# A change to a kernel

A Trainium2 kernel in Tile for eight cores. Each change is traced through the code before it is run; then its result is given, and at the end why.

## The inputs

From the reference program:

~~~python
D_MODEL = 1024
BATCH = 1
SEQ = 1024
DEPTH = 1
HEAD_DIM = 64
A_Q_HEADS = 8
A_KV_HEADS = 2
B_HEADS = 8
D_MIX = (A_Q_HEADS + B_HEADS) * HEAD_DIM
A_Q_W = A_Q_HEADS * HEAD_DIM
A_KV_W = A_KV_HEADS * HEAD_DIM
B_W = B_HEADS * HEAD_DIM
D_IN = A_Q_W + 2 * A_KV_W + 3 * B_W
WINDOW = 128
BLOCK = 128
ROT_DIMS = HEAD_DIM // 4
ROPE_THETA = 500000.0
GRID_W = 64
NA_ROWS_MAX = 8
NA_COLS = 16
N_EXPERTS = 32
TOP_K = 4
D_FF = 1024
SWIGLU_LIMIT = 7.0
SWIGLU_ALPHA = 1.702
MOE_BLOCK = 128
EPS = 1e-5
NEG = -1e30
kernel_name = "hybrid_swa_natten_moe_adaln"
_first_inputs = setup_float32
_narrow_inputs = setup_float32
_drawn_inputs = setup_float32
def setup_float32(seed: int = 0) -> dict:
    key = jax.random.key(0)
    ks = jax.random.split(key, 20)
    f32 = jnp.float32
    nrm = lambda k, shape, sc: jax.random.normal(k, shape, f32) * sc
    return {
        "x": nrm(ks[0], (BATCH, SEQ, D_MODEL), 1.0),
        "c": nrm(ks[1], (BATCH, D_MODEL), 1.0),
        "w_ada": nrm(ks[2], (DEPTH, D_MODEL, 6 * D_MODEL), D_MODEL ** -0.5),
        "b_ada": nrm(ks[3], (DEPTH, 6 * D_MODEL), 0.02),
        "w_in": nrm(ks[4], (DEPTH, D_MODEL, D_IN), D_MODEL ** -0.5),
        "sink": nrm(ks[5], (DEPTH, A_Q_HEADS), 1.0),
        "rpb": nrm(ks[6], (DEPTH, B_HEADS, 2 * NA_ROWS_MAX - 1, 2 * NA_COLS - 1), 0.5),
        "g_out_a": 1.0 + nrm(ks[7], (DEPTH, A_Q_W), 0.02),
        "g_out_b": 1.0 + nrm(ks[8], (DEPTH, B_W), 0.02),
        "w_out": nrm(ks[9], (DEPTH, D_MIX, D_MODEL), D_MIX ** -0.5),
        "w_router": nrm(ks[10], (DEPTH, D_MODEL, N_EXPERTS), D_MODEL ** -0.5),
        "b_router": nrm(ks[11], (DEPTH, N_EXPERTS), 0.01),
        "w_gate_up": nrm(ks[12], (DEPTH, N_EXPERTS, D_MODEL, 2 * D_FF), D_MODEL ** -0.5),
        "b_gate_up": nrm(ks[13], (DEPTH, N_EXPERTS, 2 * D_FF), 0.01),
        "w_down": nrm(ks[14], (DEPTH, N_EXPERTS, D_FF, D_MODEL), D_FF ** -0.5),
        "b_down": nrm(ks[15], (DEPTH, N_EXPERTS, D_MODEL), 0.01),
        "g_final": 1.0 + nrm(ks[16], (D_MODEL,), 0.02),
    }
def setup_float32(seed=0):
    import zlib
    import numpy as np
    out = dict(_first_inputs(seed))
    spreads = {}
    factors = {}
    for name, (base, spread) in spreads.items():
        noise = np.random.default_rng([zlib.crc32(name.encode()), seed]).standard_normal(out[name].shape)
        drawn = base * np.exp(spread * noise) if base else spread * noise
        out[name] = __import__('jax').numpy.asarray(drawn.astype(out[name].dtype))
    for name, factor in factors.items():
        out[name] = (out[name] * factor).astype(out[name].dtype)
    return out
def setup_float32(seed=0):
    out = dict(_narrow_inputs(seed))
    wider = {'sink': 6.69,
     'g_out_a': 3.14,
     'g_out_b': 3.15,
     'b_gate_up': 12.0,
     'b_down': 12.0,
     'g_final': 3.26}
    for name, times in wider.items():
        mean = out[name].mean()
        out[name] = (mean + times * (out[name] - mean)).astype(out[name].dtype)
    return out
def setup_float32(seed=0):
    import zlib
    import numpy as np
    out = dict(_drawn_inputs(seed))
    spreads = {}
    factors = {}
    for name, (base, spread) in spreads.items():
        noise = np.random.default_rng([zlib.crc32(name.encode()), seed]).standard_normal(out[name].shape)
        drawn = base * np.exp(spread * noise) if base else spread * noise
        out[name] = __import__('jax').numpy.asarray(drawn.astype(out[name].dtype))
    for name, factor in factors.items():
        out[name] = (out[name] * factor).astype(out[name].dtype)
    return out
def setup_inputs():
    return {k: jnp.asarray(v).astype(jnp.bfloat16) for k, v in setup_float32(0).items()}
~~~

## The kernel

This version passes the check below. Parts that the changes do not touch are left out, as marked.

~~~python
import numpy as np
import ml_dtypes
import concourse.bass as bass
import concourse.tile as tile
from concourse import mybir
from concourse.kernels.custom_comms.mesh import tile_mesh_allgather_device, tile_mesh_alltoall_device
BF = mybir.dt.bfloat16
F32 = mybir.dt.float32
ALU = mybir.AluOpType
ACTF = mybir.ActivationFunctionType
AX = mybir.AxisListType
RG = [list(range(8))]
NEG = -1e30
P = 128
def input_shard_spec():
    return {
        "w_gate_up": (None, ("core_a", "core_b"), None, None),
        "b_gate_up": (None, ("core_a", "core_b"), None),
        "w_down": (None, ("core_a", "core_b"), None, None),
    }
FP16 = mybir.dt.float16
I32 = mybir.dt.int32
U32 = mybir.dt.uint32
ET = mybir.EngineType
def consts_np():
    pos = np.arange(1024, dtype=np.float32)
    inv = (np.float32(500000.0) ** (-np.arange(0, 16, 2, dtype=np.float32) / np.float32(16))).astype(np.float32)
    ang = pos[:, None] * inv[None, :]
    cs, sn = np.cos(ang).astype(np.float32), np.sin(ang).astype(np.float32)
    rope = np.concatenate([cs, cs, -sn, sn], axis=1).reshape(8, 128, 32).transpose(1, 0, 2).reshape(128, 256)
    q = np.arange(128)[:, None]
    k = np.arange(128)[None, :]
    maskA = np.zeros((128, 384), np.float32)
    maskA[:, 0:128] = np.where(k >= q, 0, NEG)
    maskA[:, 256:384] = np.where(k <= q, 0, NEG)
    qq = np.arange(64)
    cst = np.clip(qq - 8, 0, 48)
    D = np.zeros((32, 64, 64), np.float32)
    for kk in range(64):
        for qv in range(64):
            if cst[qv] <= kk < cst[qv] + 16:
                D[kk - qv + 15, kk, qv] = 1.0
            else:
                D[31, kk, qv] = 1.0
    ident = np.eye(128, dtype=np.float32)
    U = (q < k).astype(np.float32)
    tokid = (np.arange(8)[None, :] * 128 + np.arange(128)[:, None]).astype(np.float32)
    f32pack = np.concatenate([ident, rope], axis=1)
    bfpack = np.concatenate([ident, U, maskA], axis=1).astype(ml_dtypes.bfloat16)
    slot = tokid.copy()
    trash = 1024 + np.arange(128, dtype=np.float32)[:, None]
    iota16 = np.tile(np.arange(16, dtype=np.float32), (128, 1))
    iota64 = np.tile(np.arange(64, dtype=np.float32), (128, 1))
    rpack = np.concatenate([tokid, trash, iota16, iota64], axis=1)
    R = np.zeros((32, 2, 8, 128), np.float32)
    for qv in range(128):
        R[qv % 16, 0, qv // 16, qv] = 1.0
        R[16 + qv % 16, 1, qv // 16, qv] = 1.0
    return (np.ascontiguousarray(f32pack), np.ascontiguousarray(bfpack),
            np.ascontiguousarray(D.reshape(32, 4096).astype(ml_dtypes.bfloat16)),
            np.ascontiguousarray(rpack), np.ascontiguousarray(rpack.astype(np.float16)), np.ascontiguousarray(R.reshape(32, 2048).astype(np.float16)))
class K:
    pass
def rsq(nc, wp, s, out, x, scale, eps, n):
    y = wp.tile([P, n], F32, name="nry", tag=f"nry{n}")
    nc.gpsimd.tensor_scalar(out=y[:], in0=x, scalar1=scale, scalar2=eps, op0=ALU.mult, op1=ALU.add)
    nc.gpsimd.tensor_tensor(out=out, in0=y[:], in1=s.mhalf[:, 0:n], op=ALU.pow)
def colrow(nc, s, out, col, n):
    for h in range(0, n, 4):
        gp = s.ps.tile([P, 4, P], F32, name="gp", tag="mm")
        for j in range(h, h + 4):
            nc.tensor.matmul(gp[:, j - h, :], lhsT=col[:, j:j + 1].to_broadcast([P, P]), rhs=s.identf, start=True, stop=True)
        nc.scalar.copy(out=out[:, h * P:(h + 4) * P], in_=gp[:].rearrange("p a b -> p (a b)"))
def phase_attention(tc, ins, s):
    nc = tc.nc
    cp, wp, ps, big = s.cp, s.wa, s.ps, s.big
    pid = s.pid
    ld, ld2 = nc.sync, nc.scalar
    f32p, bfp, Dt, rpk, rpk16, Rk = consts_np()
    wada = big.tile([P, 8, 6, P], BF, name="wada")
    hT = big.tile([P, 8, 1024], BF, name="hT")
    wqkv = big.tile([P, 8, 384], BF, name="wqkv")
    wq2 = big.tile([P, 8, 384], BF, name="wq2")
    qkv = big.tile([P, 8, 384], BF, name="qkv")
    qkT = big.tile([P, 2, 1024], BF, name="qkT")
    T2b = big.tile([P, 960], BF, name="T2b")
    T2s = big.tile([P, 576], BF, name="T2s")
    SbA = [big.tile([P, 385], F32, name=f"SbA{i}") for i in range(3)]
    rowb = big.tile([P, 384], F32, name="rowb")
    o = [big.tile([P, 8, 64], BF, name=f"o{i}") for i in range(2)]
    Dm = big.tile([P, 4096], BF, name="Dm")
    c8 = cp.tile([8, P], BF, name="c8")
    ld2.dma_start(out=c8[:], in_=ins["c"][0, :].rearrange("(a p) -> a p", p=P))
    cf_t = nc.inline_tensor(f32p, name="cf_tab")
    cf = cp.tile([P, 128], F32, name="cf")
    ld2.dma_start(out=cf[:], in_=cf_t[:, 0:128])
    cb_t = nc.inline_tensor(bfp, name="cb_tab")
    cb = cp.tile([P, 256], BF, name="cb")
    maskA = big.tile([P, 384], BF, name="maskA")
    ld2.dma_start(out=cb[:], in_=cb_t[:, 0:256])
    bada = cp.tile([48, P], BF, name="bada")
    ld2.dma_start(out=bada[:], in_=ins["b_ada"][0, :].rearrange("(a p) -> a p", p=P))
    ct = wp.tile([8, P], F32, name="ct")
    nc.scalar.activation(out=ct[:], in_=c8[:], func=ACTF.Exp, scale=-1.0)
    chain = []
    def paced(d, lag):
        if len(chain) >= lag:
            tc.add_manual_dep(d.ins, chain[-lag].ins.name, mybir.DependencyInfo(mybir.DependencyClass.Sync, mybir.DependencyReason.DATA), reason="pace")
        chain.append(d)
    wa_v = ins["w_ada"][0].rearrange("(k p) (s c) -> p k s c", p=P, s=6)
    def load_ada(sec):
        paced(ld.dma_start(out=wada[:, :, sec, :], in_=wa_v[:, :, sec, bass.ds(pid * P, P)]), 3)
    for sec in range(2):
        load_ada(sec)
    orx = [big.tile([P, 8, 64], BF, name=f"orx{i}") for i in range(2)]
    xts = []
    xtt = [big.tile([P, 2, 1024], BF, name=f"xt{j}", tag=f"xt{j}") for j in range(4)]
    xts = [xtt[j // 2][:, j % 2, :] for j in range(8)]
    def load_x(j):
        paced(ld.dma_start(out=xts[j], in_=ins["x"][0, j * P:(j + 1) * P, :]), 4)
    load_x(0)
    load_x(1)
    win = ins["w_in"]
    kvh = pid // 4
    offs = [pid * 64, pid * 64 + 768, kvh * 64 + 512, pid * 64 + 1280, kvh * 64 + 640, pid * 64 + 1792]
    for g, o_ in enumerate(offs):
        paced(ld.dma_start(out=wqkv[:, :, g * 64:(g + 1) * 64], in_=win[0, :, bass.ds(o_, 64)].rearrange("(k p) n -> p k n", p=P)), 4)
    for j in range(2, 5):
        load_x(j)
    rcf = big.tile([P, 256], F32, name="rcf")
    paced(ld.dma_start(out=rcf[:], in_=cf_t[:, 128:384]), 4)
    paced(ld.dma_start(out=maskA[:], in_=cb_t[:, 256:640]), 4)
    rpbT = cp.tile([32, 15], BF, name="rpbT")
    nc.vector.memset(rpbT[:], NEG)
    with nc.allow_non_contiguous_dma(reason="tiny"):
        ld.dma_start(out=rpbT[0:31, :], in_=ins["rpb"][0, bass.ds(pid, 1), :, :].rearrange("a o m -> m (a o)"))
    paced(ld.dma_start(out=Dm[0:32, :], in_=nc.inline_tensor(Dt, name="d_tab")[:]), 4)
    for j in range(5, 8):
        load_x(j)
    sinkb = cp.tile([P, 1], BF, name="sinkb")
    ld.dma_start(out=sinkb[:], in_=ins["sink"][0:1, bass.ds(pid, 1)].to_broadcast([P, 1]))
    gouts = cp.tile([8, P], BF, name="gouts")
    ld.dma_start(out=gouts[0:4, :], in_=ins["g_out_a"][0, :].rearrange("(a p) -> a p", p=P))
    ld.dma_start(out=gouts[4:8, :], in_=ins["g_out_b"][0, :].rearrange("(a p) -> a p", p=P))
    for sec in range(2, 6):
        load_ada(sec)
    wo = big.tile([P, 8, 1024], BF, name="wo")
    for k in range(4):
        paced(ld.dma_start(out=wo[:, 2 * k:2 * k + 2, :], in_=ins["w_out"][0, 256 * k:256 * k + 256, :].rearrange("(r p) n -> p r n", p=P)), 3)
    xown = big.tile([P, 1024], BF, name="xown")
    paced(ld.dma_start(out=xown[:], in_=ins["x"][0, bass.ds(pid * P, P), :]), 3)
    wr_bf = big.tile([P, 8, 32], BF, name="wr_bf")
    paced(ld.dma_start(out=wr_bf[:], in_=ins["w_router"][0].rearrange("(k p) n -> p k n", p=P)), 3)
    br_bf = big.tile([P, 32], BF, name="br_bf")
    ld.dma_start(out=br_bf[:], in_=ins["b_router"][0:1, :].to_broadcast([P, 32]))
    s.late_loads()
    identf = cf[:]
# ... lines 158 to 160 left out
    S3 = ps.tile([P, 1536], F32, name="S3", tag="S")
    O8 = ps.tile([P, 8, 64], F32, name="O8", tag="o")
    def warm(n):
        for _ in range(n):
            nc.tensor.matmul(O8[:].rearrange("p a b -> p (a b)"), lhsT=ident, rhs=cb[:].unsqueeze(1).to_broadcast([P, 2, 256]), start=True, stop=True)
    warm(6)
    ct1 = wp.tile([8, P], F32, name="ct1")
    nc.vector.tensor_scalar(out=ct1[:], in0=ct[:], scalar1=1.0, scalar2=None, op0=ALU.add)
    ct2 = wp.tile([8, P], F32, name="ct2")
    nc.vector.reciprocal(ct2[:], ct1[:])
    ca = wp.tile([8, P], F32, name="ca")
    nc.vector.tensor_mul(ca[:], ct2[:], c8[:])
    cps = ps.tile([P, 8], F32, name="cps", tag="mm")
    nc.tensor.transpose(cps[:], ca[:], identf[0:8, 0:8])
    cT = cp.tile([P, 8, 2], BF, name="cT")
    nc.vector.tensor_copy(out=cT[:, :, 0], in_=cps[:])
    nc.vector.tensor_sub(cT[:, :, 1], cps[:], cT[:, :, 0])
    mod = cp.tile([P, 48], F32, name="mod")
    badaT = cp.tile([P, 48], F32, name="badaT")
    modgs = [None, None]
    secs = [(0, 2), (2, 6)]
    def mod_part(h):
        s0, s1 = secs[h]
        n = s1 - s0
        mps = ps.tile([P, n, 2], F32, name="mps", tag="mm")
        for m in range(n):
            for k in range(8):
                nc.tensor.matmul(mps[:, m, :], lhsT=wada[:, k, s0 + m, :], rhs=cT[:, k, :], start=(k == 0), stop=(k == 7))
        msb = cp.tile([P, n], F32, name=f"msb{h}")
        nc.vector.tensor_reduce(out=msb[:], in_=mps[:], axis=AX.X, op=ALU.add)
        modgs[h] = cp.tile([P, 8, n], F32, name=f"modg{h}")
        tile_mesh_allgather_device(tc, modgs[h][:], msb[:], "R p m -> S p R m", replica_groups=RG)
    def mod_use(h):
        s0, s1 = secs[h]
        sl = slice(8 * s0, 8 * s1)
        nc.vector.tensor_add(mod[:, sl].rearrange("p (m r) -> p m r", m=s1 - s0), modgs[h][:].rearrange("p r m -> p m r"), badaT[:, sl].rearrange("p (m r) -> p m r", m=s1 - s0))
    mod_part(0)
    bps = ps.tile([P, 48], BF, name="bps", tag="tp")
    nc.tensor.transpose(bps[:], bada[:], ident[0:48, 0:48])
    nc.vector.tensor_copy(out=badaT[:], in_=bps[:])
    ss = cp.tile([P, 8], F32, name="ss")
    rs = cp.tile([P, 8], F32, name="rs")
    def x_t(j):
        xt = xts[j]
        tp = ps.tile([P, 8, P], BF, name="tp", tag="tp")
        for k in range(8):
            nc.tensor.transpose(tp[:, k, :], xt[:, k * P:(k + 1) * P], ident)
        junk = wp.tile([P, 1024], BF, name="junk", tag="junk")
        nc.vector.tensor_copy(out=hT[:, :, j * P:(j + 1) * P], in_=tp[:])
        nc.scalar.activation(out=junk[:], in_=xt, func=ACTF.Square, accum_out=ss[:, j:j + 1])
        rsq(nc, wp, s, rs[:, j:j + 1], ss[:, j:j + 1], 1.0 / 1024, 1e-5, 1)
# ... lines 212 to 217 left out
    sc1 = cp.tile([P, 16], F32, name="sc1")
    nc.vector.tensor_scalar(out=sc1[:, 0:8], in0=mod[:, 8:16], scalar1=1.0, scalar2=None, op0=ALU.add)
    s.mod, s.sc1 = mod, sc1
    modb = cp.tile([P, 8], BF, name="modb")
# ... lines 222 to 227 left out
    nsink = cp.tile([P, 1], F32, name="nsink")
    def sink_prep():
        nc.vector.tensor_scalar(out=nsink[:], in0=sinkb[:], scalar1=-1.0, scalar2=None, op0=ALU.mult)
        for t in SbA:
            nc.gpsimd.tensor_copy(out=t[:, 384:385], in_=nsink[:])
    rbp = ps.tile([P, 384], F32, name="rbp", tag="mm")
# ... lines 234 to 236 left out
    gmb = big.tile([P, 1024], F32, name="gmb", tag="xt0")
    scb = big.tile([P, 1024], F32, name="scb", tag="xt1")
    shb = big.tile([P, 1024], F32, name="shb", tag="xt2")
    gT = cp.tile([P, 8], F32, name="gT")
    wr = Dm[:, 3072:3584].bitcast(F32).rearrange("p (k c) -> p k c", k=8)
    wrf = Dm[:, 3584:4096].bitcast(F32).rearrange("p (k c) -> p k c", k=8)
    br = cp.tile([P, 32], F32, name="br")
    def mod_rows():
        mod_use(1)
        nc.vector.tensor_scalar(out=mod[:, 32:40], in0=mod[:, 32:40], scalar1=1.0, scalar2=None, op0=ALU.add)
        mtp = ps.tile([32, P], F32, name="mtp", tag="tp")
        nc.tensor.transpose(mtp[:], mod[:, 16:48], identf)
        mts = big.tile([32, P], F32, name="mts")
        nc.vector.tensor_copy(out=mts[:], in_=mtp[:])
        scr = s.scr
        nc.gpsimd.dma_start(out=scr[:, :], in_=mts[:])
        for i, dst in enumerate((gmb, shb, scb)):
            nc.gpsimd.dma_start(out=dst[:], in_=scr[8 * i:8 * i + 8, :].rearrange("(o a) p -> o (a p)", o=1).to_broadcast([P, 1024]))
    def router_prep():
        nc.vector.tensor_mul(wr, wr_bf[:], mod[:, 32:40].unsqueeze(2).to_broadcast([P, 8, 32]))
        nc.vector.tensor_copy(out=wrf, in_=wr_bf[:])
    def router_bias():
        bcp = ps.tile([32, 1], F32, name="bcp", tag="mm")
        for k in range(8):
            nc.tensor.matmul(bcp[:], lhsT=wrf[:, k, :], rhs=mod[:, 24 + k:25 + k], start=(k == 0), stop=(k == 7))
        bcs = big.tile([32, 1], F32, name="bcs")
        nc.vector.tensor_copy(out=bcs[:], in_=bcp[:])
        brp = ps.tile([P, 32], F32, name="brp", tag="mm")
        nc.tensor.matmul(brp[:], lhsT=bcs[:].to_broadcast([32, P]), rhs=identf[0:32, 0:32], start=True, stop=True)
        nc.vector.tensor_add(br[:], brp[:], br_bf[:])
    def bias_tables(half):
# ... lines 268 to 270 left out
        tb = ps.tile([P, 32, 16], F32, name="tb", tag="mm")
# ... lines 272 to 291 left out
    def proj(j):
        pj = ps.tile([P, 384], F32, name="pj", tag="mm")
        for k in range(8):
            nc.tensor.matmul(pj[:], lhsT=hT[:, k, j * P:(j + 1) * P], rhs=wq2[:, k, :], start=(k == 0), stop=(k == 7))
        nc.vector.scalar_tensor_tensor(out=qkv[:, j, :], in0=pj[:], scalar=rs[:, j:j + 1], in1=rowb[:], op0=ALU.mult, op1=ALU.add)
        xr = qkv[:, j, 0:256].rearrange("p (g c) -> p g c", g=2)
        t1 = wp.tile([P, 2, 16], F32, name="t1", tag="t1")
        t2 = wp.tile([P, 2, 16], F32, name="t2", tag="t2")
        nc.gpsimd.tensor_mul(t1[:], xr[:, :, 0:16], rope[:, j:j + 1, 0:16].to_broadcast([P, 2, 16]))
        nc.gpsimd.tensor_mul(t2[:, :, 0:8], xr[:, :, 8:16], rope[:, j:j + 1, 16:24].to_broadcast([P, 2, 8]))
        nc.gpsimd.tensor_mul(t2[:, :, 8:16], xr[:, :, 0:8], rope[:, j:j + 1, 24:32].to_broadcast([P, 2, 8]))
        nc.gpsimd.tensor_add(xr[:, :, 0:16], t1[:], t2[:])
    def qk_t(j):
        tq = ps.tile([P, 2, P], BF, name="tq", tag="tp")
        for g in range(2):
            nc.tensor.transpose(tq[:, g, :], qkv[:, j, g * P:(g + 1) * P], ident)
        nc.scalar.copy(out=qkT[:, :, j * P:(j + 1) * P], in_=tq[:])
# ... lines 309 to 311 left out
    def window(u):
        br_, j = u
        if br_ == 0:
            lo, hi = max(0, j - 1), min(7, j + 1)
            return lo, (hi - lo + 1) * P
        if 2 <= j <= 5:
            return j - 2, 576
        return (0 if j < 2 else 4), 512
    def scores(u):
        br_, j = u
# ... lines 322 to 327 left out
        S = S3[:, so_:so_ + nk]
# ... lines 329 to 337 left out
        else:
# ... lines 339 to 344 left out
            Sb = wp.tile([P, 576], F32, name="Sb", tag="Sb")
            off, ne = 0, nk
        nm = wp.tile([P, 1], F32, name="nm", tag="nm", bufs=3)
        nc.vector.tensor_tensor_reduce(out=Sb[:, off:off + nk], in0=S, in1=bias, scale=-0.125, scalar=init, op0=ALU.add, op1=ALU.min, accum_out=nm[:])
        Pb = wp.tile([P, 577], BF, name="Pb", tag="Pb", bufs=4)
        den = wp.tile([P, 1], F32, name="den", tag="den", bufs=4)
# ... lines 351 to 353 left out
    def ptrans(u):
        nk, Pb, den, _ = st_u[u]
        pt = ps.tile([P, 5, P], BF, name="pt", tag="tp")
        PT = wp.tile([P, 5, P], BF, name="PT", tag="PT", bufs=3)
# ... lines 358 to 368 left out
    def outp(u):
        br_, j = u
        blk, nk = window(u)
        nk, Pb, den, PT = st_u[u]
        rd = wp.tile([P, 1], F32, name="rd", tag="rd", bufs=3)
        nc.vector.reciprocal(rd[:], den[:])
        O = O8[:, octr[0] % 8, :]
# ... lines 376 to 382 left out
    A, B = 0, 1
# ... lines 384 to 407 left out
    for step in range(40):
        if step < 8:
            proj(step)
            if step < 6:
                x_t(step + 2)
            if step == 1:
                sink_prep()
            if step in (2, 3):
                bias_tables(step - 2)
            if step == 5:
                mod_part(1)
                gps = ps.tile([P, 8], BF, name="gps", tag="tp")
                nc.tensor.transpose(gps[:], gouts[:], ident[0:8, 0:8])
                nc.vector.tensor_copy(out=gT[:], in_=gps[:])
        unit_step()
        if 4 <= step < 8:
            unit_step()
        if 1 <= step < 9:
            qk_t(step - 1)
            done_t = step - 1
        if step == 8:
            mod_rows()
        if step == 10:
            router_prep()
        if not (q_s or q_x or q_o):
            break
    so = cp.tile([P, 2], F32, name="so")
    ro2 = cp.tile([P, 2], F32, name="ro2")
    mT = Dm[:, 2048:3072].rearrange("p (k c) -> p k c", k=8)
    ta = big.tile([P, 1024], F32, name="ta")
    x2 = cp.tile([P, 1024], F32, name="x2")
    s2 = cp.tile([P, 2], F32, name="s2")
    xT = Dm[:, 0:2048].bitcast(F32).rearrange("p (k c) -> p k c", k=8)
    z = big.tile([P, 1024], F32, name="z", tag="xt3")
    def heads(br_):
        tp = ps.tile([P, 4, P], BF, name="tp", tag="tp")
        for g in range(4):
            nc.tensor.transpose(tp[:, g, :], orx[br_][:, 2 * g:2 * g + 2, :].rearrange("p r c -> p (r c)"), ident)
        nc.vector.tensor_mul(mT[:, 4 * br_:4 * br_ + 4, :], tp[:], gT[:, 4 * br_:4 * br_ + 4].unsqueeze(2).to_broadcast([P, 4, P]))
        junkb = wp.tile([P, 8, 64], BF, name="junk3", tag="junk")
        nc.scalar.activation(out=junkb[:], in_=orx[br_][:], func=ACTF.Square, accum_out=so[:, br_:br_ + 1])
        rsq(nc, wp, s, ro2[:, br_:br_ + 1], so[:, br_:br_ + 1], 1.0 / 512, 1e-5, 1)
    def mixed(br_, n):
        sl = slice(n * 512, (n + 1) * 512)
        pw = ps.tile([P, 512], F32, name="pw", tag="mm")
        for k in range(4):
            nc.tensor.matmul(pw[:], lhsT=mT[:, 4 * br_ + k, :], rhs=wo[:, 4 * br_ + k, sl], start=(k == 0), stop=(k == 3))
        dst = ta if br_ == 0 else x2
        nc.vector.scalar_tensor_tensor(out=dst[:, sl], in0=pw[:], scalar=ro2[:, br_:br_ + 1], in1=gmb[:, sl], op0=ALU.mult, op1=ALU.mult)
        nc.vector.tensor_add(dst[:, sl], dst[:, sl], (xown if br_ == 0 else ta)[:, sl])
    def sq(n):
        sl = slice(n * 512, (n + 1) * 512)
        junk4 = wp.tile([P, 512], BF, name="junk4", tag="junk")
        nc.scalar.activation(out=junk4[:], in_=x2[:, sl], func=ACTF.Square, scale=1.0 / 32, accum_out=s2[:, n:n + 1])
# ... lines 462 to 464 left out
    router_bias()
    warm(4)
    heads(1)
    mixed(1, 0)
    mixed(1, 1)
    sq(0)
    nc.gpsimd.tensor_mul(z[:, 0:512], x2[:, 0:512], scb[:, 0:512])
    for n in range(2):
        xp = ps.tile([P, 4, P], F32, name="xp", tag="mm")
        for k in range(4):
            nc.tensor.transpose(xp[:, k, :], x2[:, n * 512 + k * P:n * 512 + (k + 1) * P], identf)
        if n == 0:
            nc.scalar.copy(out=xT[:, 0:4, :], in_=xp[:])
            sq(1)
            nc.vector.tensor_mul(z[:, 512:1024], x2[:, 512:1024], scb[:, 512:1024])
        else:
            nc.vector.tensor_copy(out=xT[:, 4:8, :], in_=xp[:])
    s.x2 = x2
    y2 = cp.tile([P, 1], F32, name="y2")
    nc.gpsimd.tensor_scalar(out=y2[:], in0=s2[:, 0:1], scalar1=s2[:, 1:2], scalar2=1e-5, op0=ALU.add, op1=ALU.add)
    r2 = cp.tile([P, 1], F32, name="r2")
    nc.gpsimd.tensor_tensor(out=r2[:], in0=y2[:], in1=s.mhalf[:, 0:1], op=ALU.pow)
    lg = ps.tile([P, 32], F32, name="lg", tag="mm")
    for k in range(8):
        nc.tensor.matmul(lg[:], lhsT=xT[:, k, :], rhs=wr[:, k, :], start=(k == 0), stop=(k == 7))
    h2 = big.tile([P, 1024], BF, name="h2")
    s.h2 = h2
    def h2_half(n):
        sl = slice(n * 512, (n + 1) * 512)
        nc.vector.scalar_tensor_tensor(out=h2[:, sl], in0=z[:, sl], scalar=r2[:], in1=shb[:, sl], op0=ALU.mult, op1=ALU.add)
    def h2_send(n):
        sl = slice(n * 512, (n + 1) * 512)
        tile_mesh_allgather_device(tc, s.h2all[0:1024, sl], h2[:, sl], "R p n -> S (R p) n", replica_groups=RG)
# ... lines 498 to 500 left out
    L = cp.tile([P, 32], F32, name="L")
    nc.vector.scalar_tensor_tensor(out=L[:], in0=lg[:], scalar=r2[:], in1=br[:], op0=ALU.mult, op1=ALU.add)
    v8 = cp.tile([P, 8], F32, name="v8")
    nc.vector.max(out=v8[:], in_=L[:])
    nv = cp.tile([P, 1], F32, name="nv")
    nc.vector.tensor_scalar(out=nv[:], in0=v8[:, 0:1], scalar1=-1.0, scalar2=None, op0=ALU.mult)
    eL = cp.tile([P, 32], F32, name="eL")
    nc.scalar.activation(out=eL[:], in_=L[:], func=ACTF.Exp, bias=nv[:])
    gm = cp.tile([P, 32], F32, name="gm")
    gs = cp.tile([P, 1], F32, name="gs")
    nc.vector.scalar_tensor_tensor(out=gm[:], in0=L[:], scalar=v8[:, 3:4], in1=eL[:], op0=ALU.is_ge, op1=ALU.mult, accum_out=gs[:])
    gr = cp.tile([P, 1], F32, name="gr")
    nc.vector.reciprocal(gr[:], gs[:])
    G = cp.tile([P, 32], F32, name="G")
# ... lines 515 to 517 left out
    silu0 = cp.tile([P, 1], F32, name="silu0")
    nc.scalar.activation(out=silu0[:], in_=nv[:], func=ACTF.Silu)
    s.bias_gu()
    GT = cp.tile([32, P], BF, name="GT")
    Gt = ps.tile([32, P], F32, name="Gt", tag="mm")
# ... lines 523 to 525 left out
def route_common(tc, s):
    nc = tc.nc
    cp, ps, rp = s.cp, s.ps, s.rp
    Gl = rp.tile([P, 8, 8], F32, name="Gl")
    s.first_route = nc.vector.tensor_copy(out=Gl[:], in_=s.Ga[:, :, bass.ds((s.pid_dve // 2) * 8, 8)])
    Mb = rp.tile([P, 8, 8], BF, name="Mb")
    nc.vector.tensor_scalar(out=Mb[:], in0=Gl[:], scalar1=0.0, scalar2=None, op0=ALU.is_gt)
    pp = ps.tile([P, 8, 8], F32, name="posp", tag="mm")
# ... lines 534 to 536 left out
    cps = ps.tile([P, 8], F32, name="cntp", tag="mm")
    for j in range(8):
        nc.tensor.matmul(cps[:], lhsT=s.ones[:], rhs=Mb[:, j, :], start=(j == 0), stop=(j == 7))
    inv = rp.tile([P, 64], F32, name="inv")
    nc.vector.tensor_scalar(out=inv[:], in0=Mb[:].rearrange("p a b -> p (a b)"), scalar1=-100.0, scalar2=100.0, op0=ALU.mult, op1=ALU.add)
    posi = rp.tile([P, 64], I32, name="posi")
    nc.vector.tensor_copy(out=posi[:], in_=pp[:].rearrange("p a b -> p (a b)"))
    hii = rp.tile([P, 64], I32, name="hii")
    nc.vector.tensor_scalar(out=hii[:], in0=posi[:], scalar1=4, scalar2=None, op0=ALU.logical_shift_right)
    loi = rp.tile([P, 64], I32, name="loi")
    nc.vector.tensor_scalar(out=loi[:], in0=posi[:], scalar1=15, scalar2=None, op0=ALU.bitwise_and)
    hif = rp.tile([P, 8, 8], FP16, name="hif")
    nc.vector.tensor_copy(out=hif[:].rearrange("p a b -> p (a b)"), in_=hii[:])
    lof = rp.tile([P, 8, 8], FP16, name="lof")
    nc.vector.tensor_add(lof[:].rearrange("p a b -> p (a b)"), loi[:], inv[:])
    s.Gl, s.hif, s.lof = Gl, hif, lof
    s.A = rp.tile([P, 8, 8, 32], FP16, name="A")
    s.Bo = rp.tile([P, 8, 8, 16], FP16, name="Bo")
    s.BB = rp.tile([P, 8, 8, 32], FP16, name="BB")
    s.idx = cp.tile([P, 8, 4], U32, name="idx")
    s.gsl = cp.tile([P, 8, 4], F32, name="gsl")
    def counts():
        cnt = rp.tile([P, 8], F32, name="cnt")
        nc.vector.tensor_copy(out=cnt[:], in_=cps[:])
        cnti = cp.tile([1, 40], I32, name="cnti")
        nc.vector.tensor_copy(out=cnti[:, 0:8], in_=cnt[0:1, :])
        nc.vector.tensor_scalar(out=cnti[:, 8:16], in0=cnt[0:1, :], scalar1=1.0, scalar2=512.0, op0=ALU.max, op1=ALU.min)
        ivd = rp.tile([P, 8, 8], F32, name="ivd")
        nc.vector.tensor_tensor(out=ivd[:], in0=s.rpk[:, 0:8].unsqueeze(1).to_broadcast([P, 8, 8]), in1=cnt[:].unsqueeze(2).to_broadcast([P, 8, 8]), op=ALU.is_ge)
        s.cnti, s.ivd = cnti, ivd
        s.cnt = cnt
    s.counts = counts
    def over_counts():
        cnt = s.cnt
        cnto = cp.tile([1, 24], I32, name="cnto")
        c0 = rp.tile([1, 8], F32, name="c0")
        nc.vector.tensor_scalar(out=c0[:], in0=cnt[0:1, :], scalar1=-512.0, scalar2=0.0, op0=ALU.add, op1=ALU.max)
        nc.vector.tensor_scalar(out=cnto[:, 8:16], in0=c0[:], scalar1=1.0, scalar2=512.0, op0=ALU.max, op1=ALU.min)
        ov = rp.tile([1, 8], F32, name="ov")
        nov = rp.tile([1, 2], F32, name="nov")
        nc.vector.tensor_scalar(out=ov[:], in0=cnt[0:1, :], scalar1=512.0, scalar2=None, op0=ALU.is_gt)
        nc.vector.tensor_reduce(out=nov[:, 0:1], in_=ov[:], axis=AX.X, op=ALU.add)
        ky = rp.tile([1, 8], F32, name="ky")
        nc.vector.tensor_scalar(out=ky[:], in0=s.rpk16[0:1, 9:17], scalar1=-1.0, scalar2=8.0, op0=ALU.mult, op1=ALU.add)
        nc.vector.tensor_mul(ky[:], ky[:], ov[:])
        k8 = rp.tile([1, 8], F32, name="k8")
        nc.vector.max(out=k8[:], in_=ky[:])
        sel = rp.tile([1, 8], F32, name="sel")
        nc.vector.scalar_tensor_tensor(out=sel[:], in0=ky[:], scalar=k8[:, 0:1], in1=c0[:], op0=ALU.is_equal, op1=ALU.mult, accum_out=nov[:, 1:2])
        nc.vector.tensor_copy(out=cnto[:, 16:18], in_=nov[:])
        nc.vector.tensor_scalar(out=cnto[:, 18:19], in0=nov[:, 1:2], scalar1=1.0, scalar2=512.0, op0=ALU.max, op1=ALU.min)
        nc.vector.tensor_scalar(out=k8[:], in0=k8[:], scalar1=-1.0, scalar2=8.0, op0=ALU.mult, op1=ALU.add)
        nc.vector.tensor_scalar(out=cnto[:, 0:8], in0=k8[:], scalar1=7.0, scalar2=None, op0=ALU.min)
        s.cnto = cnto
    s.over_counts = over_counts
def route_part(tc, s, e0, e1):
    nc = tc.nc
    ps, rp = s.ps, s.rp
    ne = e1 - e0
    es = slice(e0, e1)
    sh16, sh32 = [P, 8, ne, 16], [P, 8, ne, 32]
    tok16, iota16, iota64 = s.rpk16[:, 0:8], s.rpk16[:, 9:25], s.rpk16[:, 25:89]
    nc.vector.tensor_tensor(out=s.Bo[:, :, es, :], in0=iota16.unsqueeze(1).unsqueeze(1).to_broadcast(sh16), in1=s.lof[:, :, es].unsqueeze(3).to_broadcast(sh16), op=ALU.is_equal)
    nc.vector.tensor_tensor(out=s.BB[:, :, es, 16:32], in0=s.Bo[:, :, es, :], in1=s.Gl[:, :, es].unsqueeze(3).to_broadcast(sh16), op=ALU.mult)
    nc.vector.tensor_tensor(out=s.A[:, :, es, :], in0=iota64[:, 0:32].unsqueeze(1).unsqueeze(1).to_broadcast(sh32), in1=s.hif[:, :, es].unsqueeze(3).to_broadcast(sh32), op=ALU.is_equal)
    nc.vector.tensor_tensor(out=s.BB[:, :, es, 0:16], in0=s.Bo[:, :, es, :], in1=tok16.unsqueeze(2).unsqueeze(2).to_broadcast(sh16), op=ALU.mult)
    Ls = rp.tile([32, ne * 4, 8], FP16, name=f"Ls{e0}")
    def sums():
        s.Lp = ps.tile([32, ne, 32], F32, name="Lp", tag="mm")
        for e in range(e0, e1):
            for j in range(8):
                nc.tensor.matmul(s.Lp[:, e - e0, :], lhsT=s.BB[:, j, e, :], rhs=s.A[:, j, e, :], start=(j == 0), stop=(j == 7))
    def lists():
        nc.vector.tensor_copy(out=Ls[:].rearrange("p a b -> p (a b)"), in_=s.Lp[:].rearrange("p a b -> p (a b)"))
        to_lists(tc, s, Ls, ne, s.idx[:, es, :], s.ivd[:, es, 0:4], s.gsl[:, es, :])
    return sums, lists
def to_lists(tc, s, Ls, ne, idx, ivd, gsl):
    nc = tc.nc
    idp = s.ps.tile([P, 2, ne * 4], F32, name="idp", tag="mm")
    Rv = s.Rk[:].rearrange("k (g r q) -> k g r q", g=2, r=8)
    for g in range(2):
        for r in range(8):
            nc.tensor.matmul(idp[:, g, :], lhsT=Rv[:, g, r, :], rhs=Ls[:, :, r], start=(r == 0), stop=(r == 7))
    nc.vector.scalar_tensor_tensor(out=idx, in0=ivd, scalar=s.rpk[:, 8:9], in1=idp[:, 0, :].rearrange("p (a b) -> p a b", b=4), op0=ALU.mult, op1=ALU.add)
    nc.vector.tensor_scalar(out=gsl, in0=idp[:, 1, :].rearrange("p (a b) -> p a b", b=4), scalar1=1.0 / 1.702, scalar2=None, op0=ALU.mult)
def phase_moe(tc, ins, s):
# ... lines 623 to 631 left out
    def vals():
        why = "counts of 0/1 masks over 1024 tokens, clamped where they size an access"
        for out, lo, hi, mn, mx in ((cs, 0, 8, 0, 1024), (ns, 8, 16, 1, 512)):
            _, v = nc.values_load_multi_w_load_instructions(s.cnti[0:1, lo:hi], engs, min_val=mn, max_val=mx, skip_runtime_bounds_check_because=why)
            out.extend(v)
    kctr = [0]
    scat = {}
    def nest(c, lo, hi, base, fn):
        if lo >= hi:
            return
        with tc.If(c > base + P * lo):
            fn(lo)
            nest(c, lo + 1, hi, base, fn)
    def gather(idx, e):
        def one(ch):
            b = xgb[4 * (e % 2) + ch]
            nc.gpsimd.indirect_dma_start(out=b[:], out_offset=None, in_=s.h2all[:, :], in_offset=bass.IndirectOffsetOnAxis(ap=idx[:, ch:ch + 1], axis=0), bounds_check=1151, oob_is_err=True)
        return one
    def gather_all(e):
        if e < 8:
            g = gather(s.idx[:, e, :], e)
            g(0)
            nest(cs[e], 1, 4, 0, g)
    def transp(e):
        def one(ch):
            b = xgb[4 * (e % 2) + ch]
            tp = ps.tile([P, 8, P], BF, name="tp", tag="tp")
            for k in range(8):
                nc.tensor.transpose(tp[:, k, :], b[:, k * P:(k + 1) * P], s.ident)
            nc.vector.tensor_copy(out=xgT[e % 2][:, :, ch * P:(ch + 1) * P], in_=tp[:])
        return one
    def transp_all(e):
        t = transp(e)
        t(0)
        nest(cs[e], 1, 4, 0, t)
    def ffn(e, n, wgu, bg):
# ... lines 668 to 671 left out
        X = xgT[e % 2]
        H = hid[e % 2]
        for m in range(4):
            pg = ps.tile([P, 512], F32, name="pg", tag="mm")
            pu = ps.tile([P, 512], F32, name="pu", tag="mm")
# ... lines 677 to 687 left out
    def bias(e):
        return lambda g, m: bgT[:, g, 8 * m + e:8 * m + e + 1]
    def down(e, wd, idx, gsl, disjoint):
        def one(ch):
            H = hid[e % 2]
            y = s.wm.tile([P, 1024], BF, name="y", tag="y")
            for n in range(2):
                py = ps.tile([P, 512], F32, name="py", tag="o")
                for m in range(4):
                    nc.tensor.matmul(py[:], lhsT=H[:, m, ch * P:(ch + 1) * P], rhs=wd[:, m, n * 512:(n + 1) * 512], start=(m == 0), stop=(m == 3))
                nc.scalar.mul(out=y[:, n * 512:(n + 1) * 512], in_=py[:], mul=gsl[:, ch:ch + 1])
            sc = nc.gpsimd.indirect_dma_start(out=s.part[:, :], out_offset=bass.IndirectOffsetOnAxis(ap=idx[:, ch:ch + 1], axis=0), in_=y[:], in_offset=None, compute_op=ALU.add)
            if disjoint:
                for o_ in scat.setdefault(e, []):
                    tc.declare_no_dep(sc.ins, o_.ins, reason="disjoint rows")
                scat[e].append(sc)
        return one
# ... lines 705 to 711 left out
    s.over_counts()
# ... lines 713 to 715 left out
    bge = rp.tile([P, 2, 4], F32, name="bge")
    idxe = rp.tile([P, 1, 4], U32, name="idxe")
    gsle = rp.tile([P, 1, 4], F32, name="gsle")
    Ae = rp.tile([P, 8, 32], FP16, name="Ae")
    Be = rp.tile([P, 8, 32], FP16, name="Be")
    ive = rp.tile([P, 1, 4], F32, name="ive")
    Lx = rp.tile([32, 4, 8], FP16, name="Lx")
    def over_route(ex):
        one = bass.ds(ex, 1)
        nc.vector.tensor_tensor(out=Ae[:], in0=s.rpk16[:, 57:89].unsqueeze(1).to_broadcast([P, 8, 32]), in1=s.hif[:, :, one].to_broadcast([P, 8, 32]), op=ALU.is_equal)
        nc.vector.tensor_copy(out=Be[:], in_=s.BB[:, :, one, :].rearrange("p j o c -> p j (o c)"))
        nc.vector.tensor_copy(out=bge[:], in_=bgT[:].rearrange("p g (m e) -> p g m e", e=8)[:, :, :, one].rearrange("p g m o -> p g (m o)"))
        nc.vector.tensor_copy(out=ive[:], in_=s.ivd[:, one, 4:8])
        Lp = ps.tile([32, 32], F32, name="Lpx", tag="mm")
        for j in range(8):
            nc.tensor.matmul(Lp[:], lhsT=Be[:, j, :], rhs=Ae[:, j, :], start=(j == 0), stop=(j == 7))
        nc.vector.tensor_copy(out=Lx[:].rearrange("p a b -> p (a b)"), in_=Lp[:])
        to_lists(tc, s, Lx, 1, idxe[:], ive[:], gsle[:])
    og, ot = gather(idxe[:, 0, :], 0), transp(0)
    def over_ffn(n2):
        wgu, wd = s.wx
        ffn(0, n2, wgu, lambda g_, m: bge[:, g_, m:m + 1])
        return down(0, wd, idxe[:, 0, :], gsle[:, 0, :], False)
    def load1(off, engines, mx, mn=0):
        return nc.values_load(s.cnto[0:1, off:off + 1] if isinstance(off, int) else s.cnto[0:1, bass.ds(off, 1)], engines, min_val=mn, max_val=mx, skip_runtime_bounds_check_because=why)
    def over_first(c2, n2):
        with tc.If(c2 > 0):
            ot(0)
            def more(ch):
                og(ch)
                ot(ch)
            nest(c2, 1, 4, 0, more)
            d = over_ffn(n2)
            d(0)
            nest(c2, 1, 4, 0, d)
# ... lines 751 to 794 left out
def phase_final(tc, ins, outs, s):
    nc = tc.nc
    cp, ps = s.cp, s.ps
    gfb = s.big.tile([P, 1024], F32, name="gfb")
    gfin = s.big.tile([P, 1024], BF, name="gfin")
    bd = s.big.tile([32, 1024], BF, name="bd")
# ... lines 801 to 803 left out
    prx = s.big.tile([P, 2, 8, 512], BF, name="prx")
    fall = s.big.tile([P, 2, 8, 512], BF, name="fall")
    x3 = s.big.tile([P, 1024], F32, name="x3")
    s3 = s.big.tile([P, 2], F32, name="s3")
    wps = ps.tile([P, 512], F32, name="wps", tag="o")
# ... lines 809 to 812 left out
    for n in range(2):
        yp = ps.tile([P, 512], F32, name="yp", tag="mm")
# ... lines 815 to 820 left out
        junk = s.big.tile([P, 512], BF, name=f"junk3{n}")
        nc.scalar.activation(out=junk[:], in_=x3[:, sl], func=ACTF.Square, accum_out=s3[:, n:n + 1])
    st = s.big.tile([P, 1], F32, name="st")
    nc.gpsimd.tensor_add(st[:], s3[:, 0:1], s3[:, 1:2])
    r32 = s.big.tile([P, 1], F32, name="r32")
    rsq(nc, s.big, s, r32[:], st[:], 1.0 / 1024, 1e-5, 1)
    fin = s.big.tile([P, 1024], BF, name="fin")
# ... lines 828 to 835 left out
def kernel(tc, ins, outs):
# ... lines 837 to 840 left out
    s.h2all = nc.dram_tensor("h2all", [1152, 1024], BF)
    s.part = nc.dram_tensor("part", [1152, 1024], BF)
    half = s.pid % 2
    with tc.manual_schedule(engines={ET.PE, ET.Activation, ET.DVE, ET.Pool}), tc.sbuf_pool(name="cp", bufs=1) as cp, tc.sbuf_pool(name="we", bufs=1) as we:
        s.cp = cp
        class PS:
            def tile(self, shape, dt, name=None, tag=None):
                n = s.psb[tag]
                return s.psp.tile(shape, dt, name=name, tag=tag, bufs=n)
# ... lines 850 to 853 left out
        def after_ins(d, o_):
            tc.add_manual_dep(d.ins, o_.ins.name, mybir.DependencyInfo(mybir.DependencyClass.Sync, mybir.DependencyReason.DATA), reason="pace")
        def pace(d, after=None):
            if len(prev) >= 3:
                after_ins(d, prev[-3])
            if after is not None:
                after_ins(d, after)
            prev.append(d)
        def load_w(e, pool, slot, after=None):
            wgu = pool.tile([P, 8, 1024], BF, name=f"wgu{e}", tag=f"wgu{slot}")
            wd = pool.tile([P, 4, 1024], BF, name=f"wd{e}", tag=f"wd{slot}")
            pieces = []
            for gm in range(2):
                for kh in range(4):
                    pieces.append((wgu[:, 2 * kh:2 * kh + 2, gm * 512:(gm + 1) * 512], ins["w_gate_up"][0, e, 256 * kh:256 * kh + 256, bass.ds(half * 512 + gm * 1024, 512)].rearrange("(k p) n -> p k n", p=P)))
            for kh in range(4):
                pieces.append((wd[:, kh:kh + 1, :], ins["w_down"][0, e, bass.ds(half * 512 + kh * 128, 128), :].rearrange("(k p) n -> p k n", p=P)))
            for n, (o_, i_) in enumerate(pieces):
                pace(nc.sync.dma_start(out=o_, in_=i_), after if n == 0 else None)
            wt[e] = (wgu, wd)
        s.w = lambda e: wt[e]
        s.Ga = cp.tile([P, 8, 32], F32, name="Ga")
        ones = cp.tile([P, P], BF, name="ones")
        nc.gpsimd.memset(ones[:], 1.0)
        s.ones = ones
        s.mhalf = cp.tile([P, 8], F32, name="mhalf")
        nc.gpsimd.memset(s.mhalf[:], -0.5)
        s.bgT = cp.tile([P, 2, 32], F32, name="bgT")
        s.rpk = cp.tile([P, 9], F32, name="rpk")
        s.rpk16 = cp.tile([P, 89], FP16, name="rpk16")
        s.scr = nc.dram_tensor("scr", [32, P], F32)
        brs = []
        _, _, _, rpk, rpk16, Rk = consts_np()
        def late_loads():
            for gm in range(2):
                brs.append(s.big.tile([8, 512], BF, name=f"bgr{gm}"))
                nc.sync.dma_start(out=brs[gm][:], in_=ins["b_gate_up"][0, :, bass.ds(half * 512 + gm * 1024, 512)])
            nc.sync.dma_start(out=s.rpk[:], in_=nc.inline_tensor(np.ascontiguousarray(rpk[:, 0:9]), name="rpk_tab")[:])
            nc.sync.dma_start(out=s.rpk16[:], in_=nc.inline_tensor(rpk16, name="rpk16_tab")[:])
            load_w(0, we, 0)
            load_w(1, we, 1)
            zz = s.big.tile([P, 512], BF, name="zz")
            nc.gpsimd.memset(zz[:], 0.0)
            for j in range(3):
                pace(nc.sync.dma_start(out=s.part[384 * j:384 * j + 384, :].rearrange("(p a) (b n) -> p (a b) n", p=P, b=2), in_=zz[:].unsqueeze(1).to_broadcast([P, 6, 512])))
            pace(nc.sync.dma_start(out=s.h2all[1024:1152, :].rearrange("p (b n) -> p b n", b=2), in_=zz[:].unsqueeze(1).to_broadcast([P, 2, 512])))
        s.late_loads = late_loads
        def bias_gu():
            for gm in range(2):
                bp = s.ps.tile([P, 4, 8], BF, name="bp", tag="tp")
                for m in range(4):
                    nc.tensor.transpose(bp[:, m, :], brs[gm][:, m * P:(m + 1) * P], s.ident[0:8, 0:8])
                nc.vector.tensor_copy(out=s.bgT[:, gm, :], in_=bp[:].rearrange("p a b -> p (a b)"))
        s.bias_gu = bias_gu
        with tc.psum_pool(name="psa", bufs=2) as s.psp, tc.sbuf_pool(name="biga", bufs=1) as big, tc.sbuf_pool(name="wa", bufs=2) as wa:
            s.wa = wa
            s.big = big
            phase_attention(tc, ins, s)
        s.psb = {"mm": 4, "tp": 2, "o": 2}
        with tc.psum_pool(name="psm", bufs=2) as s.psp:
            with tc.sbuf_pool(name="wl", bufs=1, reuse_waits="tile") as wl, tc.sbuf_pool(name="mp", bufs=1, reuse_waits="tile") as mp:
                s.mp = mp
                s.xgb = [mp.tile([P, 1024], BF, name=f"xgb{i}") for i in range(8)]
                s.tmp = [[mp.tile([P, 512], BF, name=f"{nm}{i}") for i in range(2)] for nm in ("g", "u", "t")]
                for t in s.tmp[1] + s.tmp[2]:
                    nc.scalar.copy(out=t[:], in_=s.ones[:, 0:1].to_broadcast([P, 512]))
                xgT = [mp.tile([P, 8, 512], BF, name=f"xgT{i}") for i in range(2)]
                hid = [mp.tile([P, 4, 512], BF, name=f"hid{i}") for i in range(2)]
                s.xgT, s.hid = xgT, hid
                with tc.sbuf_pool(name="rp", bufs=1, reuse_waits="tile") as rp:
                    s.rp = rp
                    s.Rk = rp.tile([32, 2048], FP16, name="Rk")
                    nc.sync.dma_start(out=s.Rk[:], in_=nc.inline_tensor(Rk, name="rk_tab")[:])
                    route_common(tc, s)
                    for e in range(2, 5):
                        load_w(e, wl, e, after=s.first_route if e == 2 else None)
                    for e in range(5, 8):
                        load_w(e, we if e < 7 else wl, e - 5)
                    def load_wx(ex, wx):
                        o1, o2 = bass.ds(half * 512, 512), bass.ds(half * 512 + 1024, 512)
                        wgu, wd = ins["w_gate_up"][0], ins["w_down"][0]
                        for gm, oo in enumerate((o1, o2)):
                            for kh in range(2):
                                nc.sync.dma_start(out=wx[0][:, 4 * kh:4 * kh + 4, gm * 512:(gm + 1) * 512], in_=wgu[bass.ds(ex, 1), 512 * kh:512 * kh + 512, oo].rearrange("o (k p) n -> p (o k) n", p=P))
                        nc.sync.dma_start(out=wx[1][:], in_=wd[bass.ds(ex, 1), o1, :].rearrange("o (k p) n -> p (o k) n", p=P))
                    def first_wx():
                        s.wx = (wl.tile([P, 8, 1024], BF, name="wgux", tag="wgu3"), wl.tile([P, 4, 1024], BF, name="wdx", tag="wd3"))
                        why = "experts are 0 to 7"
                        load_wx(nc.values_load(s.cnto[0:1, 0:1], (ET.SP,), min_val=0, max_val=7, skip_runtime_bounds_check_because=why), s.wx)
                    s.load_x = lambda ex: load_wx(ex, s.wx)
                    s.first_wx = first_wx
                    with tc.sbuf_pool(name="wm", bufs=3, reuse_waits="tile") as wm:
                        s.wm = wm
                        phase_moe(tc, ins, s)()
            with tc.sbuf_pool(name="bigc", bufs=1) as big:
                s.big = big
                phase_final(tc, ins, outs, s)
~~~

## The check

Each version is built for the chip and then run in the instruction-level simulator with its race detector on. The run must end, and the outputs must be finite and agree with the reference within bounds. A version can fail by a data race, a semaphore race, a deadlock, NaN or inf, wrong values, a read of memory that it has not written, or a refusal by the build. The simulator fills memory that was never written with NaN and refuses most reads of bytes that still belong to an earlier tile. Tile gives a tile its slot at its first write; tiles of one tag take their slots in the order in which the code first writes them, while other ready work may be reordered; a deadlock over slots is found when the kernel is built.

## Change 1, to the kernel above

~~~diff
--- before.py
+++ after.py
@@ -78,7 +78,7 @@
     ld, ld2 = nc.sync, nc.scalar
     f32p, bfp, Dt, rpk, rpk16, Rk = consts_np()
     wada = big.tile([P, 8, 6, P], BF, name="wada")
-    hT = big.tile([P, 8, 1024], BF, name="hT")
+    hT = big.tile([P, 8, 1024], BF, name="hT", tag="hT")
     wqkv = big.tile([P, 8, 384], BF, name="wqkv")
     wq2 = big.tile([P, 8, 384], BF, name="wq2")
     qkv = big.tile([P, 8, 384], BF, name="qkv")
@@ -144,9 +144,6 @@
     ld.dma_start(out=gouts[4:8, :], in_=ins["g_out_b"][0, :].rearrange("(a p) -> a p", p=P))
     for sec in range(2, 6):
         load_ada(sec)
-    wo = big.tile([P, 8, 1024], BF, name="wo")
-    for k in range(4):
-        paced(ld.dma_start(out=wo[:, 2 * k:2 * k + 2, :], in_=ins["w_out"][0, 256 * k:256 * k + 256, :].rearrange("(r p) n -> p r n", p=P)), 3)
     xown = big.tile([P, 1024], BF, name="xown")
     paced(ld.dma_start(out=xown[:], in_=ins["x"][0, bass.ds(pid * P, P), :]), 3)
     wr_bf = big.tile([P, 8, 32], BF, name="wr_bf")
@@ -426,9 +423,13 @@
             qk_t(step - 1)
             done_t = step - 1
         if step == 8:
+            wo = big.tile([P, 8, 1024], BF, name="wo", tag="hT")
+            s.later_loads([(wo[:, 2 * k:2 * k + 2, :], ins["w_out"][0, 256 * k:256 * k + 256, :].rearrange("(r p) n -> p r n", p=P)) for k in range(4)])
             mod_rows()
         if step == 10:
             router_prep()
+        if step == 12:
+            router_bias()
         if not (q_s or q_x or q_o):
             break
     so = cp.tile([P, 2], F32, name="so")
@@ -443,7 +444,7 @@
         tp = ps.tile([P, 4, P], BF, name="tp", tag="tp")
         for g in range(4):
             nc.tensor.transpose(tp[:, g, :], orx[br_][:, 2 * g:2 * g + 2, :].rearrange("p r c -> p (r c)"), ident)
-        nc.vector.tensor_mul(mT[:, 4 * br_:4 * br_ + 4, :], tp[:], gT[:, 4 * br_:4 * br_ + 4].unsqueeze(2).to_broadcast([P, 4, P]))
+        s.last_heads = nc.vector.tensor_mul(mT[:, 4 * br_:4 * br_ + 4, :], tp[:], gT[:, 4 * br_:4 * br_ + 4].unsqueeze(2).to_broadcast([P, 4, P]))
         junkb = wp.tile([P, 8, 64], BF, name="junk3", tag="junk")
         nc.scalar.activation(out=junkb[:], in_=orx[br_][:], func=ACTF.Square, accum_out=so[:, br_:br_ + 1])
         rsq(nc, wp, s, ro2[:, br_:br_ + 1], so[:, br_:br_ + 1], 1.0 / 512, 1e-5, 1)
@@ -462,9 +463,8 @@
     heads(0)
     mixed(0, 0)
     mixed(0, 1)
-    router_bias()
-    warm(4)
     heads(1)
+    s.zeros(s.last_heads)
     mixed(1, 0)
     mixed(1, 1)
     sq(0)
@@ -645,13 +645,15 @@
     def gather(idx, e):
         def one(ch):
             b = xgb[4 * (e % 2) + ch]
-            nc.gpsimd.indirect_dma_start(out=b[:], out_offset=None, in_=s.h2all[:, :], in_offset=bass.IndirectOffsetOnAxis(ap=idx[:, ch:ch + 1], axis=0), bounds_check=1151, oob_is_err=True)
+            s.first_gather = nc.gpsimd.indirect_dma_start(out=b[:], out_offset=None, in_=s.h2all[:, :], in_offset=bass.IndirectOffsetOnAxis(ap=idx[:, ch:ch + 1], axis=0), bounds_check=1151, oob_is_err=True)
         return one
     def gather_all(e):
         if e < 8:
             g = gather(s.idx[:, e, :], e)
             g(0)
+            first = s.first_gather
             nest(cs[e], 1, 4, 0, g)
+            s.first_gather = first
     def transp(e):
         def one(ch):
             b = xgb[4 * (e % 2) + ch]
@@ -709,6 +711,7 @@
     lists()
     gather_all(0)
     gather_all(1)
+    s.load_rest(s.first_gather)
     s.over_counts()
     sums, lists = route_part(tc, s, 2, 4)
     why = "counts of 0/1 masks over 1024 tokens, clamped where they size an access"
@@ -891,13 +894,18 @@
             nc.sync.dma_start(out=s.rpk[:], in_=nc.inline_tensor(np.ascontiguousarray(rpk[:, 0:9]), name="rpk_tab")[:])
             nc.sync.dma_start(out=s.rpk16[:], in_=nc.inline_tensor(rpk16, name="rpk16_tab")[:])
             load_w(0, we, 0)
+        def later_loads(wo):
+            for o_, i_ in wo:
+                pace(nc.sync.dma_start(out=o_, in_=i_))
             load_w(1, we, 1)
+            load_w(2, we, 2)
+        def zeros(after):
             zz = s.big.tile([P, 512], BF, name="zz")
             nc.gpsimd.memset(zz[:], 0.0)
             for j in range(3):
-                pace(nc.sync.dma_start(out=s.part[384 * j:384 * j + 384, :].rearrange("(p a) (b n) -> p (a b) n", p=P, b=2), in_=zz[:].unsqueeze(1).to_broadcast([P, 6, 512])))
+                pace(nc.sync.dma_start(out=s.part[384 * j:384 * j + 384, :].rearrange("(p a) (b n) -> p (a b) n", p=P, b=2), in_=zz[:].unsqueeze(1).to_broadcast([P, 6, 512])), after if j == 0 else None)
             pace(nc.sync.dma_start(out=s.h2all[1024:1152, :].rearrange("p (b n) -> p b n", b=2), in_=zz[:].unsqueeze(1).to_broadcast([P, 2, 512])))
-        s.late_loads = late_loads
+        s.late_loads, s.later_loads, s.zeros = late_loads, later_loads, zeros
         def bias_gu():
             for gm in range(2):
                 bp = s.ps.tile([P, 4, 8], BF, name="bp", tag="tp")
@@ -925,10 +933,12 @@
                     s.Rk = rp.tile([32, 2048], FP16, name="Rk")
                     nc.sync.dma_start(out=s.Rk[:], in_=nc.inline_tensor(Rk, name="rk_tab")[:])
                     route_common(tc, s)
-                    for e in range(2, 5):
-                        load_w(e, wl, e, after=s.first_route if e == 2 else None)
-                    for e in range(5, 8):
-                        load_w(e, we if e < 7 else wl, e - 5)
+                    def load_rest(after):
+                        for e in range(3, 5):
+                            load_w(e, wl, e, after=after if e == 3 else None)
+                        for e in range(5, 8):
+                            load_w(e, we, e - 5)
+                    s.load_rest = load_rest
                     def load_wx(ex, wx):
                         o1, o2 = bass.ds(half * 512, 512), bass.ds(half * 512 + 1024, 512)
                         wgu, wd = ins["w_gate_up"][0], ins["w_down"][0]
~~~

### Trace

1. The hunks, in order.
- `hT` gets the explicit tag "hT" in `big` (bufs=1).
- The early `wo` tile and its four paced loads go.
- At step 8, `wo` is made with tag "hT" and its loads go through `s.later_loads`. `router_bias()` is called at step 12.
- `heads` stores `s.last_heads` (a DVE multiply).
- The old `router_bias()` and `warm(4)` go, and `s.zeros(s.last_heads)` follows `heads(1)`.
- `gather` stores `s.first_gather`, and `gather_all` restores the chunk-0 one.
- `s.load_rest(s.first_gather)` follows the first two gathers.
- `late_loads` is split. `later_loads` issues `wo`, experts 1 and 2 (the latter in `we` slot 2), and `zeros` fills `part` and rows 1024:1152 of `h2all`.
- Experts 3 and 4 load into `wl`, and 5, 6, 7 into `we` slots 0, 1, 2.

2. The shared slot. `hT` and `wo` are both [P, 8, 1024] BF, 16384 bytes per partition. `hT` is written in `x_t` through `hT[:, :, j * P:(j + 1) * P]`. The loop calls `x_t(step + 2)` for step < 6, so j = 7 comes at step 5. It is read by `lhsT=hT[:, k, j * P:(j + 1) * P]` in `proj(step)`, for the last time at step 7. Could a `wo` piece land while `proj(7)` reads? The first write of `wo` comes in code at step 8, and Tile's release of `hT` depends on all of its accessors, so the DMA waits for the PE. Nothing printed reads `hT` after step 7. Its release therefore does not need anything that needs `wo`, and no cycle arises.

3. The name `wo` in Python. `mixed` reads `wo[:, 4 * br_ + k, sl]` as a closure. The assignment sits in the loop of the same function, at step 8, and `mixed(0, 0)` runs after the loop. The four pieces k = 0..3 cover rows 0:2, 2:4, 4:6 and 6:8, all eight that `4 * br_ + k` reaches.

4. Does the loop reach step 12? `break` fires when `q_s`, `q_x` and `q_o` are empty, and `unit_step` is left out. `done_t` is 0 when step 2 runs its unit, and branch 0 at j = 0 needs tile 1 by `window`, so the first unit can start at step 3. Calls from there are 1 at step 3, 8 over steps 4 to 7, then one per step: 14 by the end of step 12. There are 16 units, each also needing transposes and outputs. At one score per call the loop is still alive at 12. The hidden body decides whether a call takes more; the printed lines give no early exit.

5. `router_bias` at step 12. It reads `wrf`, written by `router_prep` at step 10; `mod[:, 24 + k]`, written in `mod_rows` at step 8; and `br_bf`, loaded before `late_loads`. The Dm columns behind `wrf` held the table that `bias_tables` uses at steps 2 and 3, so they are free by then. `bcp` and `brp` take tag "mm", are read by DVE and are released. `proj` has ended by then. `br` is written before `L` reads it. Nothing is read ahead of its writer.

6. Removal of `warm(4)`. Those matmuls write O8 and nothing printed consumes the result. No wait goes that another reader lacks, because Tile derives the waits per instruction. Only the PE clock can differ, as the Trainium skill's TensorE page describes for idle windows.

7. `zeros`. `zz` is a tile of `s.big`, which is still `biga` when `heads(1)` has been traced. `nc.gpsimd.memset(zz[:], 0.0)` precedes the four DMAs. The first is tied to `s.last_heads`, which is bound by then. `pace` uses prev[-3], earlier weight pieces that do not depend on the MoE. Could a scatter-add reach `part` before zeroing? The scatter is traced later on the same `s.part`, and `declare_no_dep` covers only pairs of scatters, so the dependency stays. `h2_send` writes rows 0:1024, disjoint from 1024:1152, and the gather reads all of `h2all` and so waits for the fill. Coverage: 3 × 384 = 1152 rows of `part`, unchanged.

8. `first_gather`. In `gather_all(1)`, `g(0)` stands outside any `tc.If`. `first = s.first_gather` saves it and the last line restores it, so the manual dependency names an unconditional DMA. Would the gather in turn need expert 3? It reads `idx` and `h2all` only. Those come from routing, which needs no expert weight, so the edge runs one way.

9. Weight slots. Experts 0, 1, 2 fill `we` slots 0, 1, 2; 3 and 4 fill `wl` slots 3 and 4; 5, 6, 7 call `load_w(e, we, e - 5)`. Each reuse waits for the old expert's readers: 5 after 0, 6 after 1, 7 after 2. `wgux` shares tag wgu3 in `wl` with expert 3; `first_wx` needs `s.cnto`, made by `over_counts` after `load_rest`, so it comes later in code. The queue 3, 4, 5, 6, 7 follows consumption order, and the pace of three asks only for earlier pieces. Is `wt[2]` set before use? `load_w(2, we, 2)` runs at step 8. `wt[3]` onward is set before the printed `s.over_counts()`.

10. Space in the attention phase. `we` grows by 16384 + 8192 = 24576 while `big` loses 16384, a net 8192. The SBUF page of the Trainium skill puts the usable room at about 208 KiB, 212992 bytes. For `big`:
- wada 12288, hT/wo 16384, wqkv, wq2 and qkv 18432, qkT 4096;
- T2b 1920, T2s 1152, SbA 4620, rowb 1536, o 2048, Dm 8192;
- maskA 768, orx 2048, xtt 16384, rcf 1024, xown 2048;
- wr_bf and br_bf 576, mts and bcs 516, ta 4096, h2 2048, bgr 2048, zz 1024.
That is 103248. `we` is 3 × 24576 = 73728. The printed `wa` tiles come to about 22272: four ct-like tiles 4096, junk 4096, Sb 4608, Pb near 4736, PT 3840, small ones the rest. `cp` is about 10400, x2 being 4096 of it. The total is about 209648, leaving some 3300 bytes. Padding of the odd tiles takes perhaps a hundred. Tiles in the left-out lines (`bias_tables` among them) cannot be counted, so the sum fits as printed but narrowly.

11. Space in the MoE phase. Before, `we` held two slots and `wl` three (2, 3, 4). Now `we` holds three and `wl` two (3, 4). The sum is five either way, so `mp`, `rp` and `wm` see the same room.

12. Engine legality. The moved loads keep their `nc.sync` queue and plain bf16 shapes. `last_heads` and `first_gather` are instruction handles used through `.ins`, as `first_route` was. No new operand enters PSUM and none moves to GpSimd.

13. Weighing. No printed line gives a race, a cycle or an unwritten read. What remains is the narrow space margin with uncounted tiles, and the hidden `unit_step` count. The riskiest new access is the `wo` DMA into the slot of `hT`, closed by the tile release after `proj(7)`. The forecast is a pass, with a refusal for space as the main alternative.

Verdict before the run: it passes the check (chance of passing: 74 in 100).

### Result

The version passed the check.

## Why change 1 passed

A near version deadlocked:

~~~text
concourse.bass_interp.DeadlockException: Deadlock detected!
Tile hT_124 (needed by I-311, InstTensorCopy from kernel.py::207) is waiting for a slot of tag 'hT' (without tag= or offset=, a tile's tag is its name) of pool 'biga' (bufs=1); all of that tag's slots are held by wo_193.
If the tiles on a line above must be live at the same time, raise bufs= for their tag or give some of them another tag.
Core 0, ins I-329, InstTensorCopy from kernel.py::207 deadlocked waiting for instruction I-311, InstTensorCopy from kernel.py::207 to start in instruction I-329
[cut]
~~~

From that version to this one:

~~~diff
--- before.py
+++ after.py
@@ -151,6 +151,5 @@
     br_bf = big.tile([P, 32], BF, name="br_bf")
     ld.dma_start(out=br_bf[:], in_=ins["b_router"][0:1, :].to_broadcast([P, 32]))
-    wo = big.tile([P, 8, 1024], BF, name="wo", tag="hT")
-    s.late_loads([(wo[:, 2 * k:2 * k + 2, :], ins["w_out"][0, 256 * k:256 * k + 256, :].rearrange("(r p) n -> p r n", p=P)) for k in range(4)])
+    s.late_loads()
     identf = cf[:]
     rope = rcf[:].rearrange("p (j c) -> p j c", j=8)
@@ -425,4 +424,6 @@
             done_t = step - 1
         if step == 8:
+            wo = big.tile([P, 8, 1024], BF, name="wo", tag="hT")
+            s.later_loads([(wo[:, 2 * k:2 * k + 2, :], ins["w_out"][0, 256 * k:256 * k + 256, :].rearrange("(r p) n -> p r n", p=P)) for k in range(4)])
             mod_rows()
         if step == 10:
@@ -887,5 +888,5 @@
         brs = []
         _, _, _, rpk, rpk16, Rk = consts_np()
-        def late_loads(wo):
+        def late_loads():
             for gm in range(2):
                 brs.append(s.big.tile([8, 512], BF, name=f"bgr{gm}"))
@@ -894,4 +895,5 @@
             nc.sync.dma_start(out=s.rpk16[:], in_=nc.inline_tensor(rpk16, name="rpk16_tab")[:])
             load_w(0, we, 0)
+        def later_loads(wo):
             for o_, i_ in wo:
                 pace(nc.sync.dma_start(out=o_, in_=i_))
@@ -904,5 +906,5 @@
                 pace(nc.sync.dma_start(out=s.part[384 * j:384 * j + 384, :].rearrange("(p a) (b n) -> p (a b) n", p=P, b=2), in_=zz[:].unsqueeze(1).to_broadcast([P, 6, 512])), after if j == 0 else None)
             pace(nc.sync.dma_start(out=s.h2all[1024:1152, :].rearrange("p (b n) -> p b n", b=2), in_=zz[:].unsqueeze(1).to_broadcast([P, 2, 512])))
-        s.late_loads, s.zeros = late_loads, zeros
+        s.late_loads, s.later_loads, s.zeros = late_loads, later_loads, zeros
         def bias_gu():
             for gm in range(2):
~~~

The riskiest line is `wo = big.tile([P, 8, 1024], BF, name="wo", tag="hT")`, which puts `wo` in the single slot of `hT` (bufs=1). The rule, stated under "The check", is that a tile takes its slot at its first write, and tiles of one tag are first written in code order.

Here `hT` is first written by the `tensor_copy` in `x_t` and last read by `proj(7)`. `if step == 8:` makes `wo` after that, and `s.later_loads` then issues its first DMA. `hT` can be released without anything that needs `wo`, so `wo` gets the slot before `mixed` reads it.

The near version made `wo` just before `identf = cf[:]` and passed its loads to `s.late_loads`. That stands ahead of every `x_t` in the code, so `wo` took the slot first. It would be freed only after `mixed`, whose input comes through attention from `hT`. The message says this directly: `hT_124`, needed by I-311, waits for a slot while "all of that tag's slots are held by wo_193". I-311 is an InstTensorCopy at line 207, and counting lines from the hunk headers of the two diffs puts the copy into `hT` in `x_t` there. Moving the tile and its loads to step 8 is what removed the cycle. The deadlock gave no program, so nothing of that version reaches a chip. This pass was in the simulator and shows nothing about the chip.

The trace in hindsight. The forecast was right. Step 2 decided it, with `hT` last written by `x_t` at step 5, last read at step 7, and `wo` first written at step 8. No step's conclusion is found false, but two details are. Step 8 has `h2all` come from routing, though `h2_send` and `zeros` fill it; neither needs the weights of expert 3 or a later one, so its edge still runs one way. Step 7 calls every prev[-3] a weight piece, though for the `h2all` fill it is the first `part` fill, which makes no cycle either. Step 10 recounts to 103248 for `big`, 73728 for `we` and a net growth of 8192. Its `wa` and `cp` totals are rounded, and its margin of "some 3300 bytes" covers only the printed tiles, as the step itself says; the pass settles that the build found room for the rest. Step 4 rested on `unit_step`, left out, for the loop still being alive at step 12; the pass supports it. Steps 5 and 9 leaned on left-out lines for the earlier use of `Dm` and for the order in which experts are consumed.

To carry over. When a tile is given the tag of another in a pool with bufs=1, compare the code positions of their first writes: the later user's first write, a prefetch DMA included, must come after the earlier tile's first write, and the earlier tile's last read must not need the later tile.
